# A change to a kernel

A Trainium2 kernel in raw Bass. Each change is traced through the code before it is run; then its result is given, and at the end why.

## The inputs

From the reference program:

~~~python
D_MODEL = 2048
BATCH = 1
SEQ = 512
DEPTH = 1
CHUNK = 64
Q_BLOCK = 128
HEAD_DIM = 128
N_FOX_HEADS = 8
N_SB_HEADS = 8
D_FOX = N_FOX_HEADS * HEAD_DIM
D_SB = N_SB_HEADS * HEAD_DIM
D_MIX = D_FOX + D_SB
D_IN = 4 * D_FOX + 3 * D_SB + N_FOX_HEADS
N_KEYS = 128
N_EXPERTS = N_KEYS * N_KEYS
PEER_HEADS = 8
PEER_TOPK = 16
PEER_DKEY = 256
PEER_HALF = PEER_DKEY // 2
PEER_TOK_BLOCK = 128
EPS = 1e-6
kernel_name = "fox_stickbreak_peer_hybrid_block"
_drawn_inputs = setup_inputs
def setup_inputs(seed: int = 0) -> dict:
    key = jax.random.key(seed)
    ks = jax.random.split(key, 14)
    f32 = jnp.float32
    nrm = lambda k, shape, scale: jax.random.normal(k, shape, f32) * scale
    return {
        "x": jax.random.normal(ks[0], (BATCH, SEQ, D_MODEL), f32),
        "attn_norm_g": 1.0 + nrm(ks[1], (DEPTH, D_MODEL), 0.02),
        "w_in": nrm(ks[2], (DEPTH, D_MODEL, D_IN), D_MODEL ** -0.5),
        "b_forget": 3.0 + nrm(ks[3], (DEPTH, N_FOX_HEADS), 0.5),
        "q_norm_g": 1.0 + nrm(ks[4], (DEPTH, HEAD_DIM), 0.02),
        "k_norm_g": 1.0 + nrm(ks[5], (DEPTH, HEAD_DIM), 0.02),
        "w_out": nrm(ks[6], (DEPTH, D_MIX, D_MODEL), D_MIX ** -0.5),
        "ffn_norm_g": 1.0 + nrm(ks[7], (DEPTH, D_MODEL), 0.02),
        "w_peer_q": nrm(ks[8], (DEPTH, D_MODEL, PEER_HEADS * PEER_DKEY), D_MODEL ** -0.5),
        "peer_sub_keys": nrm(ks[9], (DEPTH, PEER_HEADS, 2, N_KEYS, PEER_HALF), PEER_HALF ** -0.5),
        "peer_u": nrm(ks[10], (DEPTH, N_EXPERTS, D_MODEL), D_MODEL ** -0.5),
        "peer_v": nrm(ks[11], (DEPTH, N_EXPERTS, D_MODEL), PEER_HEADS ** -0.5),
    }
def setup_inputs(seed=0):
    import zlib
    import numpy as np
    out = dict(_drawn_inputs(seed))
    spreads = {}
    factors = {'q_norm_g': 7.606, 'k_norm_g': 6.608}
    for name, (base, spread) in spreads.items():
        noise = np.random.default_rng([zlib.crc32(name.encode()), seed]).standard_normal(out[name].shape)
        drawn = base * np.exp(spread * noise) if base else spread * noise
        out[name] = __import__('jax').numpy.asarray(drawn.astype(out[name].dtype))
    for name, factor in factors.items():
        out[name] = (out[name] * factor).astype(out[name].dtype)
    return out
~~~

## The kernel

This version passes the check below. Parts that the changes do not touch are left out, as marked.

~~~python
from contextlib import ExitStack
import concourse.bass as bass
from concourse import mybir
F32 = mybir.dt.float32
F32R = mybir.dt.float32r
BF16 = mybir.dt.bfloat16
U32 = mybir.dt.uint32
ALU = mybir.AluOpType
ACT = mybir.ActivationFunctionType
AX = mybir.AxisListType
P = 128
T = 512
D = 2048
TB = T // P
KC = D // P
HD = 128
NFOX = 8
NSB = 8
HEADS = NFOX + NSB
PH = 8
TOPK = 16
NKEYS = 128
GRP = 4
NGRP = NKEYS // GRP
CH = D // 512
LAG = 9
DB = TB - 1
TD = DB * P
NMAIN = NGRP - LAG
GT = 32
NGC = TD // GT
SLOTS = PH * TOPK
TILES0, TILES = 6, 10
GM = 5
GTAIL = (2, 1)
G_TAIL0 = GM * NMAIN
EPS = 1e-6
SCALE = float(HD) ** -0.5
LOWEST = -3.0e38
MASKED = -1.0e30
N_FOX = 1
N_SB = N_FOX + 4 * NFOX
N_OUT = N_SB + 3 * NSB
N_PQ = N_OUT + CH * (HEADS // 4)
N_PRO = N_PQ + 2 * PH
N_MAIN = N_PRO + GRP * LAG
N_TAIL = N_MAIN + 2 * GRP * NMAIN
N_END = N_TAIL + GRP * LAG
assert TILES0 + DB * TILES == GRP * LAG
assert G_TAIL0 + (LAG // 2) * sum(GTAIL) + 1 == SLOTS
M_PQ = N_OUT
M_PRO = M_PQ + 2 * PH
M_MAIN = M_PRO + GRP * LAG
ROW_BUFS = 3
MAIN_SLOTS = [range(GM * g, GM * g + GM) for g in range(NMAIN)]
TAIL_SLOTS = []
# ... lines 57 to 59 left out
GROUP_SLOTS = MAIN_SLOTS + TAIL_SLOTS
TOPK_STEPS = 21
FOX_OFF = [P * i * (i + 1) // 2 for i in range(TB + 1)]
COL_OFF = [0]
for _j in range(TB):
    COL_OFF.append(COL_OFF[-1] + P * (TB - _j))
TRI = FOX_OFF[TB]
def build(nc, x, attn_g, w_in, b_forget, q_g, k_g, w_out, ffn_g, ffn_row, w_pq, sub_keys, u, v, u_rows,
          v_rows, out):
    ctx = ExitStack()
    with ctx:
        def sb(name, shape, dt=F32):
            return ctx.enter_context(nc.sbuf_tensor(name, shape, dt))
        def sem(name):
            return ctx.enter_context(nc.semaphore(name))
        score_dram = nc.dram_tensor("score_scratch", [TB, P, 2 * PH * NKEYS], F32, kind="Internal").ap()
        gate_dram = nc.dram_tensor("gate_scratch", [NGC, P, NKEYS * GT], F32, kind="Internal").ap()
        act_dram = nc.dram_tensor("act_scratch", [NKEYS, P, TD], F32, kind="Internal").ap()
# ... lines 78 to 84 left out
        gh = sb("gh", [P, GRP * TD], F32R)
        gl = sb("gl", [P, GRP * TD], F32R)
# ... lines 87 to 99 left out
        def at(o, n, parts=P):
            return arena[0:parts, o:o + n]
# ... lines 102 to 105 left out
        x_tok = at(9616, D)
        q_raw, k_raw, q_sq, k_sq, qn, kn, vT, gT, vtok = (at(512 * i, 512) for i in range(9))
        prob = at(4608, TRI)
        probT = at(4608 + TRI, TRI)
        sp_ = at(4608 + 2 * TRI, TRI)
        o_ = 4608 + 3 * TRI
        cl = at(o_, 512, 64)
        cr = at(o_ + 512, 512, 64)
        csum = at(o_ + 1024, 512, PH)
        neg_ones = at(9984, P)
        neg_tri = at(9984 + P, P)
        strict = at(9984 + 2 * P, P)
        o_ = 9984 + 3 * P
        ident_b = at(o_, P // 2).bitcast(BF16)
# ... lines 120 to 123 left out
        flog = at(4608 + 512, 512, PH)
# ... lines 125 to 130 left out
        o_ = 6144
# ... lines 132 to 147 left out
        banks = [ctx.enter_context(nc.psum_tensor(f"bank{b}", [P, 512], F32)) for b in range(8)]
        gemm_bank = [banks[4], banks[5]]
        CHUNK_BANKS = [[banks[6], banks[7], banks[4], banks[5]], banks[0:4]]
        GATE_BANKS = [banks[6], banks[7], banks[3], banks[1]]
        DENSE_BANKS = [[banks[6], banks[7], banks[3]], banks[0:3]]
        score_dram_j = score_dram.rearrange("b p (j n) -> j p b n", n=NKEYS)
        gate_groups = gate_dram.rearrange("c p (g n) -> g p c n", n=GRP * GT)
        act_groups = act_dram.rearrange("(g e) p t -> g p e t", e=GRP)
        x_loaded = sem("x_loaded")
        const_loaded = sem("const_loaded")
        const_base = sem("const_base")
        const_ready = sem("const_ready")
        raw_loaded = [sem(f"raw_loaded{s}") for s in range(2)]
        hi_done = sem("hi_done")
        lo_done = sem("lo_done")
        unit_done = sem("unit_done")
        freed = [sem(f"gemm_freed{s}") for s in range(2)]
        sumsq_done = sem("sumsq_done")
        root_done = sem("root_done")
# ... lines 167 to 174 left out
        csum_done = sem("csum_done")
# ... lines 176 to 180 left out
        c_ready = sem("c_ready")
# ... lines 182 to 191 left out
        gate_step = sem("gate_step")
        mixed_done = sem("mixed_done")
        zt_done = sem("zt_done")
        abs_done = sem("abs_done")
        ln_step = sem("ln_step")
        sp_done = sem("sp_done")
        tri_done = sem("tri_done")
        at_done = sem("at_done")
        chunk_done = sem("chunk_done")
        chunk_out = sem("chunk_out")
        keys_loaded = sem("keys_loaded")
        score_done = sem("score_done")
        score_out = sem("score_out")
# ... lines 205 to 233 left out
        def load(sp, k, src, i=0, stride=0):
            s = k % 2
            if isinstance(i, int) and k + stride * i < 2:
                pass
            else:
                sp.wait_ge(lo_done, k - 1 + stride * i)
            sp.dma_start(raw[s][:], src).then_inc(raw_loaded[s], 16)
        def split_hi(act, k, i=0, stride=0):
            s = k % 2
            act.wait_ge(raw_loaded[s], 16 * (k // 2 + 1) + 8 * stride * i)
            if not (isinstance(i, int) and k + stride * i < 2):
                act.wait_ge(unit_done, k - 1 + stride * i)
            nc.scalar.activation(wh[s][:], raw[s][:], ACT.Copy).then_inc(hi_done, 1)
        def split_lo(pool, k, i=0, stride=0):
            s = k % 2
            pool.wait_ge(hi_done, k + 1 + stride * i)
            nc.gpsimd.tensor_tensor(wl[s][:], raw[s][:], wh[s][:].bitcast(F32),
                                    ALU.subtract).then_inc(lo_done, 1)
        def gemm(pe, k, m, i=0, stride=0, mstride=0, width=T, between=None):
            s, b = k % 2, m % 2
            w_h = wh[s][:].rearrange("p (c e) -> p c e", e=P)
# ... lines 255 to 286 left out
        def add_chunk(dve, k, done, c, set_, i=0, stride=0, dstride=0):
            for tb, bank in enumerate(set_):
                if tb < len(set_) - 1:
                    dve.wait_ge(chunk_done, done + tb + 1 + dstride * i)
                else:
                    dve.wait_ge(unit_done, k + 1 + stride * i)
                dst = acc[:, tb, c * 512:(c + 1) * 512] if isinstance(c, int) else \
                    acc[:, tb, bass.ds(c * 512, 512)]
                nc.vector.tensor_tensor(dst, bank[:], dst, ALU.add).then_inc(chunk_out, 1)
        def norm_act(act, z):
            def root(tb):
                r = TB * z + tb
                if z == 0:
                    act.wait_ge(x_loaded, 16 * TB)
                if r:
                    act.wait_ge(sumsq_done, r)
                nc.scalar.activation(squares, acc[:, tb, :], ACT.Square,
                                     accum_out=stat[:, tb:tb + 1]).then_inc(sumsq_done, 1)
                act.wait_ge(sumsq_done, r + 1)
                nc.scalar.activation(stat[:, 4 + tb:5 + tb], stat[:, tb:tb + 1], ACT.Sqrt,
                                     bias=eps[:, 0:1], scale=1.0 / D).then_inc(root_done, 1)
# ... lines 308 to 315 left out
        def norm_hi(act, z, tb):
            for a in range(4):
                g = 16 * z + 4 * tb + a
                act.wait_ge(gained, g + 1)
                nc.scalar.activation(xh[:, 4 * a:4 * a + 4, tb * P:(tb + 1) * P],
                                     scaled[g % 2].rearrange("p (c t) -> p c t", c=4),
                                     ACT.Copy).then_inc(xh_done, 1)
        def norm_dve(dve, z):
            def scale_rows(tb):
                r = TB * z + tb
                dve.wait_ge(root_done, r + 1)
                nc.vector.reciprocal(stat[:, 8 + tb:9 + tb], stat[:, 4 + tb:5 + tb]).then_inc(inv_done, 1)
                dve.wait_ge(inv_done, r + 1)
                if tb >= 2:
                    dve.wait_ge(turned, 16 * z + 4 * (tb - 1))
                nc.vector.tensor_scalar(rows[tb % 2], acc[:, tb, :], stat[:, 8 + tb:9 + tb], None,
                                        ALU.mult).then_inc(row_scaled, 1)
            def gain(n):
                g = 16 * z + n
                dve.wait_ge(turned, g + 1)
                if g >= 2:
                    dve.wait_ge(xl_done, g - 1)
                nc.vector.tensor_tensor(
                    scaled[g % 2].rearrange("p (c t) -> p c t", c=4),
                    banks[n % 8][:].rearrange("p (c t) -> p c t", c=4),
                    gains[:, z, 4 * (n % 4):4 * (n % 4) + 4].unsqueeze(2).broadcast_to([P, 4, P]),
                    ALU.mult).then_inc(gained, 1)
            def rest(n):
                g, a, tb = 16 * z + n, n % 4, n // 4
                dve.wait_ge(xh_done, g + 1)
                nc.vector.tensor_tensor(
                    xl[:, 4 * a:4 * a + 4, tb * P:(tb + 1) * P],
                    scaled[g % 2].rearrange("p (c t) -> p c t", c=4),
                    xh[:, 4 * a:4 * a + 4, tb * P:(tb + 1) * P].bitcast(F32),
                    ALU.subtract).then_inc(xl_done, 1)
# ... lines 351 to 372 left out
        def zero(n):
            return isinstance(n, int) and n <= 0
        def turn_of(r, j, second):
            return 2 * GROUP_SLOTS[r].start + second * len(GROUP_SLOTS[r]) + j
        def wait_from(eng, s, n):
            if not zero(n):
                eng.wait_ge(s, n)
        def evacuated(eng, m, i=0, ms=0):
            eng.wait_ge(freed[m % 2], m // 2 + 1 + (ms // 2) * i)
        def fox_at(buf, i):
            return buf[:, FOX_OFF[i]:FOX_OFF[i + 1]]
        def col_at(buf, j):
            return buf[:, COL_OFF[j]:COL_OFF[j + 1]]
        def mixed_at(h):
            if isinstance(h, int):
                return mixed[:, h * T:(h + 1) * T]
            return mixed[:, bass.ds(h * T, T)]
# ... lines 390 to 418 left out
            def store_scores(j0, i=0):
                j = j0 + 2 * i
                sp.wait_ge(score_out, j + 1)
                sp.dma_start(score_dram_j[j], s_out[j0 % 2].rearrange("p (b n) -> p b n", b=TB)
                             ).then_inc(score_stored[j0 % 2], 16)
# ... lines 424 to 435 left out
            def store_h(et, m, slot, i=0, ms=0):
                evacuated(sp, m, i, ms)
                sp.dma_start(act_dram[et], h_out[slot]).then_inc(h_stored[slot], 16)
# ... lines 439 to 465 left out
            def load_acts(g):
                for s in range(2):
                    sp.wait_ge(h_stored[s], g * 32 + 48)
                sp.dma_start(h_grp.rearrange("p (e t) -> p e t", e=GRP), act_groups[g]).then_inc(grp_loaded, 16)
            def load_gates(g):
                sp.dma_start(g_grp.rearrange("p (c n) -> p c n", c=NGC), gate_groups[g]).then_inc(grp_loaded, 16)
            def load_group(g):
                load_acts(g)
                load_gates(g)
# ... lines 475 to 500 left out
            def tail_sp(i, r):
                sp.wait_ge(w_lo, i * 8 + 4 * (NMAIN + r + 1))
                load_group(i * 2 + (NMAIN + 1 + r))
                for c in range(CH):
                    load(sp, N_TAIL + 4 * r + c + 2, v[i * 8 + (4 * NMAIN + 4 * r + c + 2)], i, 8)
# ... lines 506 to 519 left out
        def _(pool):
            nc.gpsimd.memset(ones[:], 1.0)
            nc.gpsimd.memset(neg_ones, -1.0)
            nc.gpsimd.memset(ident[:], 0.0)
            nc.gpsimd.memset(fox_mask, 0.0)
            nc.gpsimd.memset(eps[:], EPS)
            nc.gpsimd.memset(cl, 0.0)
            nc.gpsimd.memset(cr, 0.0).then_inc(const_base, 1)
            pool.wait_ge(const_base, 1)
            nc.gpsimd.memset(cl[32:40], -1.0)
            nc.gpsimd.memset(cr[0:PH], 1.0).then_inc(const_base, 1)
            pool.wait_ge(const_base, 2)
            nc.gpsimd.iota(iota128[:], [[1, P]], base=0, channel_multiplier=0,
                           allow_small_or_imprecise_dtypes=True)
            nc.gpsimd.iota(iota16[:], [[1, TOPK]], base=0, channel_multiplier=0,
                           allow_small_or_imprecise_dtypes=True)
            nc.gpsimd.affine_select(out=neg_tri, in_=neg_ones, compare_op=ALU.is_ge, fill=0.0,
                                    base=0, pattern=[[-1, P]], channel_multiplier=1)
            nc.gpsimd.affine_select(out=strict, in_=ones[:], compare_op=ALU.is_gt, fill=0.0,
                                    base=0, pattern=[[1, P]], channel_multiplier=-1)
            nc.gpsimd.affine_select(out=sb_mask, in_=fox_mask, compare_op=ALU.is_gt, fill=MASKED,
                                    base=0, pattern=[[1, P]], channel_multiplier=-1)
            nc.gpsimd.affine_select(out=ident[:], in_=ident[:], compare_op=ALU.not_equal, fill=1.0,
                                    base=0, pattern=[[-1, P]], channel_multiplier=1).then_inc(const_base, 1)
            pool.wait_ge(const_base, 3)
            nc.gpsimd.affine_select(out=fox_mask, in_=fox_mask, compare_op=ALU.is_ge, fill=MASKED,
                                    base=0, pattern=[[-1, P]], channel_multiplier=1)
            nc.gpsimd.tensor_copy(ident_b, ident[:]).then_inc(const_ready, 1)
            with pool.Fori(0, N_PRO // 2) as i:
                split_lo(pool, 0, i, 2)
                split_lo(pool, 1, i, 2)
            split_lo(pool, N_PRO - 1)
            split_lo(pool, N_PRO)
            with pool.Fori(0, (N_MAIN - N_PRO) // 2) as i:
                split_lo(pool, N_PRO + 1, i, 2)
                split_lo(pool, N_PRO + 2, i, 2)
            pool.wait_ge(gate_stored, 16 * NGC + 16)
            pool.wait_ge(chosen_done, 1)
            def gather(table, slot, n):
                if n >= ROW_BUFS:
                    pool.wait_ge(gather_used, n - ROW_BUFS + 1)
                nc.gpsimd.indirect_dma_start(
                    out=rows_g[n % ROW_BUFS], out_offset=None, in_=table,
                    in_offset=bass.IndirectOffsetOnAxis(ap=g_idx[:, slot:slot + 1], axis=0)
                ).then_inc(gathered[n % ROW_BUFS], 16)
# ... lines 565 to 570 left out
        def _(act):
# ... lines 572 to 574 left out
            def forget_act():
                evacuated(act, 0)
                nc.scalar.activation(ftmp, flog, ACT.Abs).then_inc(act_step, 1)
                act.wait_ge(act_step, 1)
                nc.scalar.activation(ftmp, ftmp, ACT.Exp, scale=-1.0).then_inc(act_step, 1)
                act.wait_ge(act_step, 2)
                nc.scalar.activation(ftmp, ftmp, ACT.Ln, bias=ones[0:PH, 0:1]).then_inc(act_step, 1)
            def gate_act(p):
                act.wait_ge(unit_done, p * 4 + 5)
                wait_from(act, mixed_done, p)
                nc.scalar.activation(gT, gemm_bank[0][:], ACT.Exp, scale=-1.0).then_inc(freed[0], 1)
            def exp_act(p):
                wait_from(act, pt_done, p * 4)
                for i in range(TB):
                    act.wait_ge(nmax_done, p * 4 + i + 1)
                    nc.scalar.activation(fox_at(prob, i), banks[i][:, 0:(i + 1) * P], ACT.Exp,
                                         bias=fox_stat[:, i:i + 1],
                                         accum_out=fox_stat[:, 4 + i:5 + i]).then_inc(exp_done, 1)
            def square_act(h, c):
                act.wait_ge(freed[(1 + c) % 2], h * 2 + (1 + c) // 2 + 1)
                wait_from(act, qk_normed, h * 2)
                nc.scalar.activation([q_sq, k_sq][c], [q_raw, k_raw][c], ACT.Square).then_inc(sq_done, 1)
            def value_act(k, i=0, stride=0):
                act.wait_ge(unit_done, k + 1 + stride * i)
                nc.scalar.activation(vT, gemm_bank[k % 2][:], ACT.Copy).then_inc(freed[k % 2], 1)
            def rms_act(h):
                for c, buf in enumerate((q_sq, k_sq)):
                    act.wait_ge(ss_done, h * 2 + c + 1)
                    nc.scalar.activation(buf, banks[c][:], ACT.Sqrt, bias=eps[:, 0:1],
                                         scale=1.0 / HD).then_inc(rms_done, 1)
# ... lines 605 to 623 left out
            def query_act(k, i=0):
                act.wait_ge(unit_done, k + 1 + 6 * i)
                nc.scalar.activation(qn, gemm_bank[k % 2][:], ACT.Copy, scale=SCALE).then_inc(freed[k % 2], 1)
            def softplus_act(s):
                for j in range(TB):
                    act.wait_ge(zt_done, s * 4 + j + 1)
                    nc.scalar.activation(col_at(prob, j), banks[j][:, 0:(TB - j) * P],
                                         ACT.Abs).then_inc(abs_done, 1)
                act.wait_ge(abs_done, s * 4 + 4)
                nc.scalar.activation(prob, prob, ACT.Exp, scale=-1.0).then_inc(ln_step, 1)
                act.wait_ge(ln_step, s * 2 + 1)
                nc.scalar.activation(prob, prob, ACT.Ln, bias=ones[:, 0:1]).then_inc(ln_step, 1)
            def weight_act(s):
                for j in range(TB):
                    act.wait_ge(tri_done, s * 4 + j + 1)
                    nc.scalar.activation(col_at(probT, j), banks[j][:, 0:(TB - j) * P],
                                         ACT.Exp).then_inc(at_done, 1)
            def stick_pair_act(i, peeled):
                for r in range(2):
# ... lines 643 to 665 left out
            def mix_split(k):
                act.wait_ge(mixed_done, 4 * k + 4)
                nc.scalar.activation(xh[:, 4 * k:4 * k + 4, :].rearrange("p a b -> p (a b)"),
                                     mixed[:, k * D:(k + 1) * D], ACT.Copy).then_inc(mix_hi, 1)
            mix_split(0)
            weight_act(NSB - 1)
# ... lines 672 to 678 left out
            def query_out(k, m, i=0):
                act.wait_ge(unit_done, k + 1 + 2 * i)
                nc.scalar.activation(qp[(m - M_PQ) % 2], gemm_bank[m % 2][:],
                                     ACT.Copy).then_inc(freed[m % 2], 1)
            def query_slot(j, i, first):
                if not first:
                    act.wait_ge(score_done, 2 * i + j - 1)
                query_out(N_PQ + j, M_PQ + j, i)
# ... lines 687 to 695 left out
            def gelu_act(k, m, slot, et, i=0, ks=0, ets=0):
                act.wait_ge(unit_done, k + 1 + ks * i)
                act.wait_ge(h_stored[slot], 16 + 8 * (et - slot) + 8 * ets * i)
                nc.scalar.activation(h_out[slot], gemm_bank[m % 2][:, 0:TD], ACT.Gelu).then_inc(freed[m % 2], 1)
            def weight_exp(n):
                act.wait_ge(diff_done, n)
                nc.scalar.activation(weight, weight, ACT.Exp).then_inc(gexp_done, 1)
# ... lines 703 to 707 left out
            with act.Fori(0, DB) as t:
                for j in range(TILES):
# ... lines 710 to 714 left out
                    if j >= TILES - 4:
                        q = j - (TILES - 4)
                        act.wait_ge(gate_stored, t * 64 + 16 * (q + 1))
                        for b in range(8 * q, 8 * q + 8):
                            act.wait_ge(gate_done, t * 32 + b + 3)
                            nc.scalar.activation(
                                gate_piece.rearrange("p (i t) -> p t i", t=GT)[:, 4 * (b % 8):4 * (b % 8) + 4],
                                GATE_BANKS[b % 4][:].rearrange("p (t i) -> p t i", t=4),
                                ACT.Copy).then_inc(gate_out, 1)
            et = GRP * LAG - 1
            gelu_act(N_MAIN - 1, M_MAIN - 1, et % 2, et)
            def dots_gelu(ns, q, i=0, qs=0):
                act.wait_ge(gather_used, q + qs * i)
                nc.scalar.activation(dots[:, 0:ns], dots[:, 0:ns], ACT.Gelu).then_inc(dots_act, 1)
            def tail_w_act(i, r, first=False):
                if not first:
                    act.wait_ge(unit_done, i * 8 + (N_TAIL + 4 * (r - 1)))
                for j in range(GRP):
                    act.wait_ge(w_gated, i * 8 + (NMAIN + r) * 4 + j + 1)
                    nc.scalar.activation(xh[:, 4 * (r % 2) + j, 0:TD], h_grp[:, j * TD:(j + 1) * TD],
                                         ACT.Copy).then_inc(w_hi, 1)
            def main_act(g, last):
                for k in range(8):
# ... lines 738 to 741 left out
                    for j in range(2 * k, 2 * k + 2) if k < 2 else ():
# ... lines 743 to 745 left out
                        nc.scalar.activation(gh[:, j * TD:(j + 1) * TD], h_grp[:, j * TD:(j + 1) * TD],
                                             ACT.Copy).then_inc(w_hi, 1)
                    if k == 4:
                        dots_gelu(GM, GM, g, 2 * GM)
# ... lines 750 to 768 left out
        def _(dve):
# ... lines 770 to 773 left out
            norm_dve(dve, 0)
            def copy_out(k, dst, i=0, stride=0):
                dve.wait_ge(unit_done, k + 1 + stride * i)
                nc.vector.tensor_copy(dst, gemm_bank[k % 2][:]).then_inc(freed[k % 2], 1)
            def max_dve(p):
                for i in range(TB):
                    dve.wait_ge(logits_done, p * 4 + i + 1)
                    nc.vector.tensor_reduce(fox_stat[:, i:i + 1], banks[i][:, 0:(i + 1) * P], AX.X, ALU.max,
                                            negate=True).then_inc(nmax_done, 1)
            def prob_dve(p):
                for i in range(TB):
                    dve.wait_ge(exp_done, p * 4 + i + 1)
                    nc.vector.reciprocal(fox_stat[:, 8 + i:9 + i],
                                         fox_stat[:, 4 + i:5 + i]).then_inc(rsum_inv, 1)
                for i in range(TB):
                    dve.wait_ge(rsum_inv, p * 4 + i + 1)
                    nc.vector.tensor_scalar(fox_at(prob, i), fox_at(prob, i), fox_stat[:, 8 + i:9 + i],
                                            None, ALU.mult).then_inc(prob_done, 1)
            def vtok_dve(a):
                dve.wait_ge(vt_done, a + 1)
                nc.vector.tensor_copy(vtok, banks[7][:]).then_inc(vtok_done, 1)
            def turned_dve(p):
                for j in range(TB):
                    dve.wait_ge(pt_done, p * 4 + j + 1)
                    nc.vector.tensor_copy(col_at(probT, j), banks[j][:, 0:(TB - j) * P]).then_inc(pt_out, 1)
            def gate_dve(p):
                dve.wait_ge(freed[0], p * 2 + 3)
                nc.vector.tensor_scalar(gT, gT, 1.0, None, ALU.add).then_inc(gate_step, 1)
                dve.wait_ge(gate_step, p * 2 + 1)
                nc.vector.reciprocal(gT, gT).then_inc(gate_step, 1)
                dve.wait_ge(gate_step, p * 2 + 2)
                dve.wait_ge(o_done, p + 1)
                nc.vector.tensor_tensor(mixed_at(p), banks[6][:], gT, ALU.mult).then_inc(mixed_done, 1)
            def decay_dve(h):
                wait_from(dve, logits_done, h * 4)
                pick = sel[:, h:h + 1] if isinstance(h, int) else sel[:, bass.ds(h, 1)]
                nc.vector.tensor_scalar(cl[0:PH], csum, pick, None, ALU.mult)
                nc.vector.tensor_scalar(cr[32:32 + PH], csum, pick, None, ALU.mult).then_inc(c_ready, 1)
            def rms_dve(h):
                for c, buf in enumerate((q_sq, k_sq)):
                    dve.wait_ge(rms_done, h * 2 + c + 1)
                    nc.vector.reciprocal(buf, buf).then_inc(rinv_done, 1)
                for c, (buf, src, dst) in enumerate(((q_sq, q_raw, qn), (k_sq, k_raw, kn))):
                    dve.wait_ge(rinv_done, h * 2 + c + 1)
                    nc.vector.scalar_tensor_tensor(out=dst, in0=src, scalar=qk_gain[:, 2 - c:3 - c], in1=buf,
                                                   op0=ALU.mult, op1=ALU.mult).then_inc(qk_normed, 1)
            def fox_dve(h, p):
                if p is not None:
                    max_dve(p)
                    prob_dve(p)
                else:
                    dve.wait_ge(unit_done, 1)
                    nc.vector.tensor_scalar(flog, gemm_bank[0][0:PH, :], bf[:, 0:1], None,
                                            ALU.add).then_inc(freed[0], 1)
                copy_out(1, q_raw, h, 4)
                if p is not None:
                    vtok_dve(p)
                copy_out(2, k_raw, h, 4)
                if p is not None:
                    turned_dve(p)
                    gate_dve(p)
                else:
                    dve.wait_ge(act_step, 3)
                    nc.vector.scalar_tensor_tensor(out=flog, in0=flog, scalar=0.0, in1=ftmp, op0=ALU.min,
                                                   op1=ALU.subtract).then_inc(dve_step, 1)
                    dve.wait_ge(dve_step, 1)
                    nc.vector.tensor_tensor_scan(csum, cr[0:PH], flog, 0.0, ALU.mult,
                                                 ALU.add).then_inc(csum_done, 1)
                    dve.wait_ge(csum_done, 1)
                decay_dve(h)
                rms_dve(h)
            fox_dve(0, None)
            fox_dve(1, 0)
            with dve.Fori(2, NFOX) as h:
                fox_dve(h, h - 1)
            def softplus_dve(s):
                dve.wait_ge(ln_step, s * 2 + 2)
                for j in range(TB):
                    nc.vector.scalar_tensor_tensor(out=col_at(sp_, j), in0=banks[j][:, 0:(TB - j) * P],
                                                   scalar=0.0, in1=col_at(prob, j), op0=ALU.max,
                                                   op1=ALU.add).then_inc(sp_done, 1)
                for j in range(TB):
                    dve.wait_ge(sp_done, s * 8 + j + 1)
                    diag = col_at(sp_, j)[:, 0:P]
                    nc.vector.tensor_tensor(diag, diag, strict, ALU.mult).then_inc(sp_done, 1)
            def mixed_dve(s):
                dve.wait_ge(o_done, s + (NFOX + 1))
                nc.vector.tensor_copy(mixed_at(s + NFOX), banks[6][:]).then_inc(mixed_done, 1)
            def stick_pair_dve(i, peeled):
                for r in range(2):
                    k = N_SB + 3 * r
                    s = i * 2 + r
# ... lines 866 to 882 left out
            def mix_rest(k):
                dve.wait_ge(mix_hi, k + 1)
                nc.vector.tensor_tensor(xl[:, 4 * k:4 * k + 4, :].rearrange("p a b -> p (a b)"),
                                        mixed[:, k * D:(k + 1) * D],
                                        xh[:, 4 * k:4 * k + 4, :].rearrange("p a b -> p (a b)").bitcast(F32),
                                        ALU.subtract).then_inc(mix_lo, 1)
            mix_rest(0)
            mixed_dve(NSB - 1)
# ... lines 891 to 900 left out
            dve.wait_ge(row_scaled, 2 * TB)
            nc.vector.tensor_tensor(x_tok, rows[1], gain_row, ALU.mult).then_inc(xtok_done, 1)
            nc.vector.memset(stat[:, 13:14], 0.0).then_inc(gate_out, len(GATE_BANKS))
            nc.vector.memset(stat[:, 14:15], 0.0).then_inc(gate_done, 2)
            def score_out_dve(j, i=0):
                dve.wait_ge(score_done, i * 2 + j + 1)
                if not isinstance(i, int):
                    dve.wait_ge(score_stored[j], i * 16)
                nc.vector.tensor_copy(s_out[j], banks[j][:]).then_inc(score_out, 1)
            score_out_dve(0)
            score_out_dve(1)
            with dve.Fori(1, PH) as i:
                score_out_dve(0, i)
                score_out_dve(1, i)
            def choice_dve(nth, t=None):
                count = [0]
                def step(ins):
                    count[0] += 1
                    ins.then_inc(topk_step, 1)
                    dve.wait_ge(topk_step, nth * TOPK_STEPS + count[0])
                halves = [(h, c) for h in range(PH) for c in range(2)]
                def s_of(h, c):
                    return s_cur[:, (2 * h + c) * NKEYS:(2 * h + c + 1) * NKEYS]
# ... lines 924 to 956 left out
                nc.vector.tensor_tensor(weight_h, best_h, best_h[:, :, 0:1].broadcast_to([P, PH, TOPK]),
                                        ALU.subtract).then_inc(diff_done, 1)
                nc.vector.tensor_scalar(pos2[:, 0:128], pos, 4, None, ALU.logical_shift_right)
                nc.vector.tensor_scalar(pos2[:, 128:256], pos, 15, None, ALU.bitwise_and)
# ... lines 961 to 1007 left out
            def gate_mult(g):
                dve.wait_ge(grp_loaded, g * 32 + 32)
                for j in range(GRP):
                    mine = h_grp[:, j * TD:(j + 1) * TD].rearrange("p (c t) -> p c t", c=NGC)
                    nc.vector.tensor_tensor(
                        mine, mine, g_grp.rearrange("p (c e t) -> p c e t", c=NGC, e=GRP)[:, :, j, :],
                        ALU.mult).then_inc(w_gated, 1)
            def gate_rest(g, hi_of, lo_of):
                for j in range(GRP):
                    dve.wait_ge(w_hi, g * 4 + j + 1)
                    nc.vector.tensor_tensor(lo_of(j), h_grp[:, j * TD:(j + 1) * TD], hi_of(j).bitcast(F32),
                                            ALU.subtract).then_inc(w_lo, 1)
            def lo(k):
                dve.wait_ge(hi_done, k + 1)
                nc.vector.tensor_tensor(wl[k % 2][:], raw[k % 2][:], wh[k % 2][:].bitcast(F32),
                                        ALU.subtract).then_inc(lo_done, 1)
            def dot(r, j):
                n = turn_of(r, j, False)
                b = n % ROW_BUFS
                dve.wait_ge(gathered[b], 16 * (n // ROW_BUFS + 1))
                nc.vector.tensor_tensor_reduce(out=rows_g[b], in0=rows_g[b], in1=x_tok, scale=1.0,
                                               scalar=0.0, op0=ALU.mult, op1=ALU.add,
                                               accum_out=dots[:, j:j + 1]).then_inc(gather_used, 1)
            def coefs(r):
                slots_r = GROUP_SLOTS[r]
                ns = len(slots_r)
                dve.wait_ge(dots_act, r + 1)
                nc.vector.tensor_tensor(dots[:, GM:GM + ns], dots[:, 0:ns], g_wt[:, slots_r.start:slots_r.stop],
                                        ALU.mult).then_inc(coef_done, 1)
            def add_row(r, j):
                n = turn_of(r, j, True)
                b = n % ROW_BUFS
                dve.wait_ge(gathered[b], 16 * (n // ROW_BUFS + 1))
                if j == 0:
                    dve.wait_ge(coef_done, r + 1)
                if n:
                    dve.wait_ge(gather_used, n)
                nc.vector.scalar_tensor_tensor(out=acc[:, DB, :], in0=rows_g[b],
                                               scalar=dots[:, GM + j:GM + j + 1], in1=acc[:, DB, :],
                                               op0=ALU.mult, op1=ALU.add).then_inc(gather_used, 1)
            dve.wait_ge(chosen_done, 1)
            dve.wait_ge(gwt_done, 1)
            def main_chunk(g, c):
                add_chunk(dve, N_MAIN + 8 * g + GRP + c, 12 + 8 * g + 2 * c, c, DENSE_BANKS[c % 2])
            def main_lo(g, k):
                lo(N_MAIN + 8 * g + k)
            def main_rest(g):
                gate_rest(g, lambda j: gh[:, j * TD:(j + 1) * TD], lambda j: gl[:, j * TD:(j + 1) * TD])
            def tail_rest(r):
                b = 4 * (r % 2)
                gate_rest(NMAIN + r, lambda j: xh[:, b + j, 0:TD], lambda j: xl[:, b + j, 0:TD])
# ... lines 1059 to 1091 left out
            def tail_chunk(r, c):
                add_chunk(dve, N_TAIL + 4 * r + c, 12 + 8 * (NMAIN + r) + 2 * c, c, DENSE_BANKS[c % 2])
# ... lines 1094 to 1123 left out
        def _(pe):
# ... lines 1125 to 1128 left out
            def sumsq_pe(h):
                for c, buf in enumerate((q_sq, k_sq)):
                    pe.wait_ge(sq_done, h * 2 + c + 1)
                    if c == 0:
                        wait_from(pe, pt_out, h * 4)
                    nc.tensor.matmul(banks[c][:], ones[:], buf, start=True, stop=True).then_inc(ss_done, 1)
            def logits_pe(p):
                pe.wait_ge(qk_normed, p * 2 + 2)
                pe.wait_ge(c_ready, p + 1)
                for i in range(TB):
                    n = (i + 1) * P
                    qs = slice(i * P, n)
                    nc.tensor.matmul(banks[i][:, 0:n], qn[:, qs], kn[:, 0:n], start=True, stop=False)
                    nc.tensor.matmul(banks[i][:, 0:n], cl[0:32 + PH, qs], cr[0:32 + PH, 0:n],
                                     start=False, stop=False)
                    nc.tensor.matmul(banks[i][:, qs], ident_b, fox_mask, start=False,
                                     stop=True).then_inc(logits_done, 1)
            def vturn_pe(a, k, i=0, stride=0):
                evacuated(pe, k, i, stride)
                wait_from(pe, vtok_done, a)
                for j in range(TB):
                    mm = nc.tensor.transpose(banks[7][:, j * P:(j + 1) * P], vT[:, j * P:(j + 1) * P], ident[:])
                mm.then_inc(vt_done, 1)
            def pturn_pe(p):
                pe.wait_ge(prob_done, p * 4 + 4)
                for j in range(TB):
                    for i in range(j, TB):
                        mm = nc.tensor.transpose(banks[j][:, (i - j) * P:(i - j + 1) * P],
                                                 fox_at(prob, i)[:, j * P:(j + 1) * P], ident[:])
                    mm.then_inc(pt_done, 1)
            def out_pe(a, ready, n):
                pe.wait_ge(ready, n)
                pe.wait_ge(vtok_done, a + 1)
                wait_from(pe, mixed_done, a)
                for j in range(TB):
                    mm = nc.tensor.matmul(banks[6][:, j * P:T], vtok[:, j * P:(j + 1) * P], col_at(probT, j),
                                          start=(j == 0), stop=(j == TB - 1))
                mm.then_inc(o_done, 1)
# ... lines 1167 to 1184 left out
            def z_pe(s, k, i=0):
                evacuated(pe, k, i, 6)
                evacuated(pe, k + 1, i, 6)
                if isinstance(s, int) and s == 0:
                    pe.wait_ge(pt_out, 4 * NFOX)
                else:
                    pe.wait_ge(at_done, s * 4)
                for j in range(TB):
                    nc.tensor.matmul(banks[j][:, 0:(TB - j) * P], kn[:, j * P:(j + 1) * P], qn[:, j * P:T],
                                     start=True, stop=True).then_inc(zt_done, 1)
            def tri_pe(s):
                pe.wait_ge(sp_done, s * 8 + 8)
                for j in range(TB):
                    nc.tensor.matmul(banks[j][:, 0:(TB - j) * P], neg_tri, col_at(sp_, j), start=False,
                                     stop=False, skip_group_check=True)
                    for l in range(j + 1, TB):
                        nc.tensor.matmul(banks[j][:, (l - j) * P:(TB - j) * P], neg_ones, col_at(sp_, l),
                                         start=False, stop=False, skip_group_check=True)
                    nc.tensor.matmul(banks[j][:, 0:P], ident_b, sb_mask, start=False, stop=True,
                                     skip_group_check=True).then_inc(tri_done, 1)
            def stick_pair_pe(i, peeled):
                for r in range(2):
                    k = N_SB + 3 * r
                    s = i * 2 + r
                    if peeled and r == 0:
                        logits_pe(NFOX - 1)
                        gemm(pe, k, k)
                        vturn_pe(NFOX - 1, 3, NFOX - 1, 4)
                        pturn_pe(NFOX - 1)
                        gemm(pe, k + 1, k + 1)
                        out_pe(NFOX - 1, pt_out, 4 * NFOX)
                        gemm(pe, k + 2, k + 2)
                    else:
                        z_pe(s - 1, k - 3, i)
                        gemm(pe, k, k, i, 6, 6)
                        vturn_pe(s + (NFOX - 1), k - 1, i, 6)
                        tri_pe(s - 1)
                        gemm(pe, k + 1, k + 1, i, 6, 6)
                        out_pe(s + (NFOX - 1), at_done, s * 4)
                        gemm(pe, k + 2, k + 2, i, 6, 6)
# ... lines 1225 to 1240 left out
            def score_pe(j, i=0):
                evacuated(pe, M_PQ + j, i, 2)
                wait_from(pe, score_out, i * 2 + (j - 1))
                b = j % 2
                for tb in range(TB):
                    n = i * 2 + j
                    mm = nc.tensor.matmul(banks[b][:, tb * P:(tb + 1) * P], qp[b][:, tb * P:(tb + 1) * P],
                                          keysT[:, n, :], start=True, stop=True)
                mm.then_inc(score_done, 1)
# ... lines 1250 to 1263 left out
            def gate_batch(t, b):
                pe.wait_ge(hot_done, t * 32 + b + 1)
                pe.wait_ge(gate_out, t * 32 + b + 1)
                for n in range(4):
                    mm = nc.tensor.matmul(GATE_BANKS[b % 4][:, n * P:(n + 1) * P],
                                          gh[:, (b % 2) * 512 + n * P:(b % 2) * 512 + (n + 1) * P].bitcast(F32),
                                          hot_gate[b % 2][:, n * P:(n + 1) * P], start=True, stop=True)
                mm.then_inc(gate_done, 1)
            with pe.Fori(0, DB) as t:
                for j in range(TILES):
                    q = j - (TILES - 4)
                    if q == 0:
# ... lines 1276 to 1278 left out
                        mm.then_inc(slots_turned, 1)
                    def between(part):
                        for b in ((), (), (0,), (1,), (2,), (3,), (4, 5), (6, 7))[part]:
                            gate_batch(t, 8 * q + b)
# ... lines 1283 to 1285 left out
            def v_chunk(k, d, c, a_hi, a_lo, i, stride, dstride):
                chunk_unit(pe, k, DENSE_BANKS[c % 2], True, True, a_hi, a_lo,
                           lambda tb: pe.wait_ge(chunk_out, 19 + 3 * d + tb + 3 * dstride * i), i, stride)
# ... lines 1289 to 1295 left out
            def tail_pe(i, r):
                pe.wait_ge(w_lo, i * 8 + 4 * (NMAIN + r + 1))
                w = 4 * (r % 2)
                for c in range(CH):
                    v_chunk(N_TAIL + 4 * r + c, 4 * (NMAIN + r) + c, c, lambda e: xh[:, w + e, 0:TD],
                            lambda e: xl[:, w + e, 0:TD], i, 8, 8)
# ... lines 1302 to 1305 left out
_INS = ["x", "attn_g", "w_in", "b_forget", "q_g", "k_g", "w_out", "ffn_g", "ffn_row", "w_pq",
        "sub_keys", "u", "v", "u_rows", "v_rows"]
def kernel(x, attn_norm_g, w_in, b_forget, q_norm_g, k_norm_g, w_out, ffn_norm_g, w_peer_q,
# ... lines 1309 to 1312 left out
    def arr(a):
        return np.asarray(a)
    def units(w):
        return np.ascontiguousarray(w.reshape(KC, P, -1, P).transpose(2, 1, 0, 3)).reshape(-1, P, D)
# ... lines 1317 to 1323 left out
    data = {
        "x": arr(x)[0],
        "attn_g": np.ascontiguousarray(arr(attn_norm_g)[0].reshape(KC, P).T),
        "w_in": units(wi[:, np.concatenate(cols)]),
        "b_forget": arr(b_forget)[0].reshape(PH, 1),
        "q_g": arr(q_norm_g)[0].reshape(P, 1),
# ... lines 1330 to 1345 left out
    for name in _INS:
        a = np.ascontiguousarray(data[name])
        arrays[f"in_{name}"] = a
        args.append(nc.dram_tensor(f"in_{name}", a.shape, mybir.dt.from_np(a.dtype), kind="ExternalInput").ap())
    args.append(nc.dram_tensor("out_y", (T, D), F32, kind="ExternalOutput").ap())
# ... lines 1351 to 1355 left out
~~~

## The check

Each version is built for the chip and then run in the instruction-level simulator with its race detector on. The run must end, and the outputs must be finite and agree with the reference within bounds. A version can fail by a data race, a semaphore race, a deadlock, NaN or inf, wrong values, a read of memory that it has not written, or a refusal by the build. The simulator fills memory that was never written with NaN and refuses most reads of bytes that still belong to an earlier tile.

## Change 1, to the kernel above

~~~diff
--- before.py
+++ after.py
@@ -64,6 +64,8 @@
 for _j in range(TB):
     COL_OFF.append(COL_OFF[-1] + P * (TB - _j))
 TRI = FOX_OFF[TB]
+SPLIT_COLS = TB - 1
+SP_COLS = COL_OFF[SPLIT_COLS]
 def build(nc, x, attn_g, w_in, b_forget, q_g, k_g, w_out, ffn_g, ffn_row, w_pq, sub_keys, u, v, u_rows,
           v_rows, out):
     ctx = ExitStack()
@@ -109,8 +111,15 @@
         probT = at(4608 + TRI, TRI)
         sp_ = at(4608 + 2 * TRI, TRI)
         o_ = 4608 + 3 * TRI
-        cl = at(o_, 512, 64)
-        cr = at(o_ + 512, 512, 64)
+        zeros = at(o_, 512)
+        minus = at(o_ + 512, 512)
+        cl = gh[0:96 + PH, 0:512]
+        cr = gh[0:96 + PH, 512:1024]
+        sp_hi = gh[:, 0:SP_COLS]
+        sp_lo = gl[:, 0:SP_COLS]
+        neg_tri_r = gl[:, SP_COLS:SP_COLS + P]
+        neg_ones_r = gl[:, SP_COLS + P:SP_COLS + 2 * P]
+        csum_hi = at(10576, 512, PH).bitcast(F32R)
         csum = at(o_ + 1024, 512, PH)
         neg_ones = at(9984, P)
         neg_tri = at(9984 + P, P)
@@ -157,6 +166,7 @@
         const_loaded = sem("const_loaded")
         const_base = sem("const_base")
         const_ready = sem("const_ready")
+        decay_ready = sem("decay_ready")
         raw_loaded = [sem(f"raw_loaded{s}") for s in range(2)]
         hi_done = sem("hi_done")
         lo_done = sem("lo_done")
@@ -195,6 +205,8 @@
         abs_done = sem("abs_done")
         ln_step = sem("ln_step")
         sp_done = sem("sp_done")
+        sp_hi_done = sem("sp_hi_done")
+        sp_lo_done = sem("sp_lo_done")
         tri_done = sem("tri_done")
         at_done = sem("at_done")
         chunk_done = sem("chunk_done")
@@ -523,12 +535,9 @@
             nc.gpsimd.memset(ident[:], 0.0)
             nc.gpsimd.memset(fox_mask, 0.0)
             nc.gpsimd.memset(eps[:], EPS)
-            nc.gpsimd.memset(cl, 0.0)
-            nc.gpsimd.memset(cr, 0.0).then_inc(const_base, 1)
+            nc.gpsimd.memset(minus, -1.0)
+            nc.gpsimd.memset(zeros, 0.0).then_inc(const_base, 1)
             pool.wait_ge(const_base, 1)
-            nc.gpsimd.memset(cl[32:40], -1.0)
-            nc.gpsimd.memset(cr[0:PH], 1.0).then_inc(const_base, 1)
-            pool.wait_ge(const_base, 2)
             nc.gpsimd.iota(iota128[:], [[1, P]], base=0, channel_multiplier=0,
                            allow_small_or_imprecise_dtypes=True)
             nc.gpsimd.iota(iota16[:], [[1, TOPK]], base=0, channel_multiplier=0,
@@ -541,10 +550,21 @@
                                     base=0, pattern=[[1, P]], channel_multiplier=-1)
             nc.gpsimd.affine_select(out=ident[:], in_=ident[:], compare_op=ALU.not_equal, fill=1.0,
                                     base=0, pattern=[[-1, P]], channel_multiplier=1).then_inc(const_base, 1)
-            pool.wait_ge(const_base, 3)
+            pool.wait_ge(const_base, 2)
             nc.gpsimd.affine_select(out=fox_mask, in_=fox_mask, compare_op=ALU.is_ge, fill=MASKED,
                                     base=0, pattern=[[-1, P]], channel_multiplier=1)
             nc.gpsimd.tensor_copy(ident_b, ident[:]).then_inc(const_ready, 1)
+            nc.gpsimd.tensor_copy(neg_tri_r, neg_tri).then_inc(decay_ready, 1)
+            nc.gpsimd.tensor_copy(neg_ones_r, neg_ones).then_inc(decay_ready, 1)
+            nc.gpsimd.tensor_copy(cl, zeros[0:96 + PH])
+            nc.gpsimd.tensor_copy(cr, zeros[0:96 + PH]).then_inc(const_base, 1)
+            pool.wait_ge(const_base, 3)
+            for q in (32, 96):
+                nc.gpsimd.tensor_copy(cl[q:q + PH], minus[q:q + PH]).then_inc(decay_ready, 1)
+            for q in (0, 64):
+                nc.gpsimd.tensor_scalar(cr[q:q + PH], minus[q:q + PH], -1.0, None,
+                                        ALU.mult).then_inc(decay_ready, 1)
+            pool.wait_ge(decay_ready, 6)
             with pool.Fori(0, N_PRO // 2) as i:
                 split_lo(pool, 0, i, 2)
                 split_lo(pool, 1, i, 2)
@@ -633,6 +653,9 @@
                 nc.scalar.activation(prob, prob, ACT.Exp, scale=-1.0).then_inc(ln_step, 1)
                 act.wait_ge(ln_step, s * 2 + 1)
                 nc.scalar.activation(prob, prob, ACT.Ln, bias=ones[:, 0:1]).then_inc(ln_step, 1)
+                for j in range(SPLIT_COLS):
+                    act.wait_ge(sp_done, s * 8 + 2 * j + 2)
+                    nc.scalar.activation(col_at(sp_hi, j), col_at(sp_, j), ACT.Copy).then_inc(sp_hi_done, 1)
             def weight_act(s):
                 for j in range(TB):
                     act.wait_ge(tri_done, s * 4 + j + 1)
@@ -807,8 +830,10 @@
             def decay_dve(h):
                 wait_from(dve, logits_done, h * 4)
                 pick = sel[:, h:h + 1] if isinstance(h, int) else sel[:, bass.ds(h, 1)]
-                nc.vector.tensor_scalar(cl[0:PH], csum, pick, None, ALU.mult)
-                nc.vector.tensor_scalar(cr[32:32 + PH], csum, pick, None, ALU.mult).then_inc(c_ready, 1)
+                nc.vector.tensor_scalar(cl[0:PH], csum_hi.bitcast(F32), pick, None, ALU.mult)
+                nc.vector.tensor_scalar(cl[64:64 + PH], csum, pick, None, ALU.mult)
+                nc.vector.tensor_scalar(cr[32:32 + PH], csum_hi.bitcast(F32), pick, None, ALU.mult)
+                nc.vector.tensor_scalar(cr[96:96 + PH], csum, pick, None, ALU.mult).then_inc(c_ready, 1)
             def rms_dve(h):
                 for c, buf in enumerate((q_sq, k_sq)):
                     dve.wait_ge(rms_done, h * 2 + c + 1)
@@ -833,13 +858,18 @@
                     turned_dve(p)
                     gate_dve(p)
                 else:
+                    dve.wait_ge(decay_ready, 6)
                     dve.wait_ge(act_step, 3)
                     nc.vector.scalar_tensor_tensor(out=flog, in0=flog, scalar=0.0, in1=ftmp, op0=ALU.min,
                                                    op1=ALU.subtract).then_inc(dve_step, 1)
                     dve.wait_ge(dve_step, 1)
-                    nc.vector.tensor_tensor_scan(csum, cr[0:PH], flog, 0.0, ALU.mult,
+                    nc.vector.tensor_tensor_scan(csum, cr[0:PH].bitcast(F32), flog, 0.0, ALU.mult,
                                                  ALU.add).then_inc(csum_done, 1)
                     dve.wait_ge(csum_done, 1)
+                    nc.vector.tensor_copy(csum_hi, csum).then_inc(csum_done, 1)
+                    dve.wait_ge(csum_done, 2)
+                    nc.vector.tensor_tensor(csum, csum, csum_hi.bitcast(F32), ALU.subtract).then_inc(csum_done, 1)
+                    dve.wait_ge(csum_done, 3)
                 decay_dve(h)
                 rms_dve(h)
             fox_dve(0, None)
@@ -852,10 +882,13 @@
                     nc.vector.scalar_tensor_tensor(out=col_at(sp_, j), in0=banks[j][:, 0:(TB - j) * P],
                                                    scalar=0.0, in1=col_at(prob, j), op0=ALU.max,
                                                    op1=ALU.add).then_inc(sp_done, 1)
-                for j in range(TB):
-                    dve.wait_ge(sp_done, s * 8 + j + 1)
+                    dve.wait_ge(sp_done, s * 8 + 2 * j + 1)
                     diag = col_at(sp_, j)[:, 0:P]
                     nc.vector.tensor_tensor(diag, diag, strict, ALU.mult).then_inc(sp_done, 1)
+                for j in range(SPLIT_COLS):
+                    dve.wait_ge(sp_hi_done, s * SPLIT_COLS + j + 1)
+                    nc.vector.tensor_tensor(col_at(sp_lo, j), col_at(sp_, j), col_at(sp_hi, j).bitcast(F32),
+                                            ALU.subtract).then_inc(sp_lo_done, 1)
             def mixed_dve(s):
                 dve.wait_ge(o_done, s + (NFOX + 1))
                 nc.vector.tensor_copy(mixed_at(s + NFOX), banks[6][:]).then_inc(mixed_done, 1)
@@ -1139,8 +1172,7 @@
                     n = (i + 1) * P
                     qs = slice(i * P, n)
                     nc.tensor.matmul(banks[i][:, 0:n], qn[:, qs], kn[:, 0:n], start=True, stop=False)
-                    nc.tensor.matmul(banks[i][:, 0:n], cl[0:32 + PH, qs], cr[0:32 + PH, 0:n],
-                                     start=False, stop=False)
+                    nc.tensor.matmul(banks[i][:, 0:n], cl[:, qs], cr[:, 0:n], start=False, stop=False)
                     nc.tensor.matmul(banks[i][:, qs], ident_b, fox_mask, start=False,
                                      stop=True).then_inc(logits_done, 1)
             def vturn_pe(a, k, i=0, stride=0):
@@ -1194,12 +1226,20 @@
                                      start=True, stop=True).then_inc(zt_done, 1)
             def tri_pe(s):
                 pe.wait_ge(sp_done, s * 8 + 8)
+                pe.wait_ge(sp_lo_done, s * SPLIT_COLS + SPLIT_COLS)
+                pe.wait_ge(decay_ready, 6)
+                def suffix(j, l):
+                    dst = banks[j][:, (l - j) * P:(TB - j) * P]
+                    if l < SPLIT_COLS:
+                        for part in (sp_hi, sp_lo):
+                            nc.tensor.matmul(dst, neg_tri_r if l == j else neg_ones_r, col_at(part, l),
+                                             start=False, stop=False, skip_group_check=True)
+                    else:
+                        nc.tensor.matmul(dst, neg_tri if l == j else neg_ones, col_at(sp_, l), start=False, stop=False,
+                                         skip_group_check=True)
                 for j in range(TB):
-                    nc.tensor.matmul(banks[j][:, 0:(TB - j) * P], neg_tri, col_at(sp_, j), start=False,
-                                     stop=False, skip_group_check=True)
-                    for l in range(j + 1, TB):
-                        nc.tensor.matmul(banks[j][:, (l - j) * P:(TB - j) * P], neg_ones, col_at(sp_, l),
-                                         start=False, stop=False, skip_group_check=True)
+                    for l in range(j, TB):
+                        suffix(j, l)
                     nc.tensor.matmul(banks[j][:, 0:P], ident_b, sb_mask, start=False, stop=True,
                                      skip_group_check=True).then_inc(tri_done, 1)
             def stick_pair_pe(i, peeled):
~~~

### Trace

1. The hunks in order.
 - Constants: SPLIT_COLS = 3, SP_COLS = COL_OFF[3].
 - Arena: `zeros` and `minus` take the old `cl`/`cr` words. `cl`, `cr`, `sp_hi` move into `gh`; `sp_lo`, `neg_tri_r`, `neg_ones_r` into `gl`; `csum_hi` is placed at 10576.
 - Semaphores `decay_ready`, `sp_hi_done`, `sp_lo_done`.
 - Pool prologue: memsets changed, `const_base` renumbered, copies into `gh`/`gl`, six `decay_ready` increments.
 - ACT `softplus_act`: three high copies.
 - DVE `decay_dve`: four writes. `fox_dve`: split of `csum`. `softplus_dve`: interleaved masks and three low parts.
 - PE: `logits_pe` operands, `tri_pe` waits and `suffix`.

2. Sizes. COL_OFF is 0, 512, 896, 1152, 1280, so SP_COLS = 1152. `gh` and `gl` have GRP * TD = 4 * 384 = 1536 words. `neg_tri_r` is 1152..1280 and `neg_ones_r` 1280..1408 of `gl`, inside it and clear of `sp_lo`. `cl` is 0..512 and `cr` 512..1024 of `gh`, on 104 partitions; both overlap `sp_hi`, taken up in step 7.
 In the arena TRI = 1280, so o_ = 8448: `zeros` 8448..8960, `minus` 8960..9472, `csum` 9472..9984, then the constants from 9984. `ident_b` ends at 10432. Two bf16 masks of 128 columns would end at 10560. `csum_hi` is 10576..11088. The definitions on the left-out arena lines cannot be checked; `x_tok` (9616..11664) covers the range, and it is written by DVE only after the second norm, long after `decay_dve(7)`. No printed live buffer meets `csum_hi`.

3. Pool prologue. Do the renumbered counts still close? `zeros` brings `const_base` to 1, the `ident` select to 2, the `cr` copy to 3. `pool.wait_ge(const_base, 2)` stands before `fox_mask` is rewritten and before `ident_b`, `neg_tri_r` and `neg_ones_r` read their sources. `neg_tri` comes from a select issued before the `ident` select that carries the increment. The Trainium skill warns that consecutive Pool instructions are no barrier between the Q7 cores, but `pool.wait_ge(const_base, 2)` stands between the writes of these sources and the copies. `cl` and `cr` are zeroed, wait 3 follows, and only then are rows 32, 96 of `cl` and 0, 64 of `cr` filled. Increments of `decay_ready`: 1 + 1 + 2 + 2 = 6, equal to the value in all its waits. Any waits on `const_base` by other engines lie on left-out lines; none is printed.

4. Legality of the F32R operands. Each F32R matmul operand of this change has its bytes produced under that type. `cl`/`cr` come from `tensor_copy` and `tensor_scalar` to F32R views; `sp_hi` from ACT Copy; `sp_lo` from DVE subtract; `neg_tri_r`/`neg_ones_r` from Pool copies. Raw memsets into `cl` are gone. Elementwise reads use `.bitcast(F32)`: `csum_hi`, `sp_hi`, `cr[0:PH]` in the scan. Start partitions are 0, 32, 64, 96, with 8 rows, so the last row is 103. Both sides of each new matmul are F32R: `cl` with `cr`, `neg_tri_r` or `neg_ones_r` with a part.

5. Decay arithmetic. Contraction rows 0..7: csum_hi * pick times 1; 32..39: -1 times csum_hi * pick; 64..71: csum_lo * pick times 1; 96..103: -1 times csum_lo * pick. All other rows are zero. The sum is c[query] - c[key] in two parts, as before. `tensor_tensor_scan` reads `cr[0:PH]` = (-1)(-1) = 1, after `dve.wait_ge(decay_ready, 6)`. `csum_done` goes 1, 2, 3 with a wait after each, so the copy reads the finished scan, and the in-place subtract the finished copy. `pick` selects one head with the output scaled by it; a 0 or 1 leaves the high part exact.

6. Can a `decay_dve` write hit a matmul still reading `cl`? For h = 1 `wait_from(dve, logits_done, 4)` covers logits of head 0; for h = 7 the value is 28. The increment sits on the last matmul of each i, and the skill says matmuls complete in program order. For h = 0 the zero wait is skipped, but no logits exist yet and `decay_ready` 6 orders Pool's fills. `c_ready` is on the fourth write of the in-order DVE queue. Closed.

7. `sp_hi` over `cl`/`cr`. The last read of `cl` is `logits_pe(NFOX - 1)` in the peeled step. `z_pe(0)` waits `pt_out` 32, which follows the probabilities of head 7, hence `logits_done` 32. ACT's high copy waits `sp_done`, which DVE issues after `ln_step`, after `abs_done`, after `zt_done`. So the overwrite follows every read, and no `decay_dve` comes later, the Fox loop being over on DVE.

8. Softplus counts. For s, j: first write brings `sp_done` to 8s+2j+1, the mask waits for it and brings 8s+2j+2. ACT waits 8s+2j+2: s = 0 gives 2, 4, 6; s = 3 gives 26, 28, 30; s = 7 gives 58, 60, 62. `tri_pe` still waits 8s+8. DVE waits `sp_hi_done` 3s+1..3s+3; PE waits `sp_lo_done` 3s+3, 24 at the end. Reuse: `sp_hi` of s+1 is written after `zt_done` of s+1, and `z_pe(s+1)` waits `at_done` 4(s+1), which follows every `tri_done` of s. `sp_` itself is rewritten after `ln_step` of s+1, on the same chain; DVE already waited for ACT's copies, so ACT's reads are past too.

9. Does the ACT to DVE round trip form a cycle? ACT, inside `softplus_act(s)`, now blocks on `softplus_dve(s)`, whose first wait is `ln_step`, already given by ACT. DVE then waits for ACT's copies, which need only masks issued earlier on DVE. A cycle needs DVE to have, ahead of `softplus_dve(s)`, a wait fed by ACT after `softplus_act(s)`. The orders in `stick_pair_act` and `stick_pair_dve` are partly left out. On PE, the gemm of value unit k-1 precedes `z_pe`, so `value_act` can run ahead of softplus; `tri_pe` precedes the gemm of k+1, so that key copy lies after softplus. After the loop ACT prints `mix_split(0)` then `weight_act(NSB - 1)`, and DVE `mix_rest(0)` then `mixed_dve`. Nothing printed shows a cycle.

10. `tri_pe` shapes. Destination width (TB - l) * P equals the width of `col_at(part, l)`. j = 0, l = 0: 512, `neg_tri_r`, high and low; l = 1: bank columns 128..512, 384 wide; l = 3: columns 384..512, F32 `neg_ones`. j = 2: l = 2 256 wide, l = 3 128 wide. j = 3: F32 `neg_tri` on `sp_` column 3. Every old term is present once, split or whole, with `start=False` onto the scores as before. DVE's reads of `banks[j]` are done by `sp_done` 8s+8, so PE does not meet a reader in a bank. Both constants are ordered by `decay_ready` 6.

11. Later users of `gh` and `gl` are the gate phase and the main loop. Their printed reads follow the second norm, itself behind the output projection that needs the last `tri_pe`. An earlier use of `gh` or `gl` would lie on left-out lines; none is printed.

12. Weighing. No printed line leads to a failure. The riskiest access is ACT's `sp_hi` write over `cl`/`cr`, closed by `act.wait_ge(sp_done, s * 8 + 2 * j + 2)` through `zt_done`. What remains uncertain is the left-out order in the stick pairs and the arena around 10576. The forecast is a pass.

Verdict before the run: it passes the check (chance of passing: 80 in 100).

### Result

The version passed the check. It also gave the right result on a Trainium2 chip.

## Why change 1 passed

A near version failed with a data race:

~~~text
RaceCondition: Serialization hazard (Pool instruction with Q7 core 0 reading SBUF partitions 32-47 then Pool instruction with Q7 core 2 reading SBUF partitions 32-47): the earlier instruction is Pool instruction #25 and engine Pool is only synchronized with Pool instructions through #24 when the current instruction issues; two Q7 cores both reading, or both writing, the same 16 SBUF partitions at the same time can corrupt data and hang the Pool engine (seen on trn2 hardware). Make the Pool engine wait for the earlier instruction's completion before it issues the current one.
Earlier instruction:
[cut]
~~~

From that version to this one:

~~~diff
--- before.py
+++ after.py
@@ -565,4 +565,5 @@
                 nc.gpsimd.tensor_scalar(cr[q:q + PH], minus[q:q + PH], -1.0, None,
                                         ALU.mult).then_inc(decay_ready, 1)
+            pool.wait_ge(decay_ready, 6)
             with pool.Fori(0, N_PRO // 2) as i:
                 split_lo(pool, 0, i, 2)
~~~

The riskiest place is the end of the Pool prologue. For q = 32, `nc.gpsimd.tensor_copy(cl[q:q + PH], minus[q:q + PH])` starts at partition 32, so Q7 core 0 reads rows 32 to 39. After the other three fills, the next Pool work is `split_lo`, which reads `raw[s][:]` and `wh[s][:]` over all 128 partitions from start 0, so core 2 serves 32 to 47. The Trainium skill says consecutive Pool instructions are no barrier between the cores. `split_lo` itself waits only on `hi_done`, which ACT raises and which says nothing about the copy.

`pool.wait_ge(decay_ready, 6)` closes it. The two constant copies, the two `cl` fills and the two `cr` fills give exactly six increments.

The near version differs by that one line. Its message names core 0, then core 2, both reading partitions 32-47, and Pool synchronized only through #24. Instruction #25 is likely the `cl` fill at q = 32, and the current one likely the first `split_lo`; the text is cut. The deciding rule, two cores on the same 16 partitions, comes from the message. In the starting kernel, `nc.gpsimd.memset(cl[32:40], -1.0)` was followed by `pool.wait_ge(const_base, 2)`, which this change removes.

The trace in hindsight. The forecast was right. Step 3 decided the Pool prologue: it recounted the six `decay_ready` increments and matched them to the waits. It never asked what Pool's own wait before `split_lo` protects, though the fills start at 32, 64 and 96, so the real danger was closed only in passing. Step 12 names the `sp_hi` write over `cl`/`cr` as the riskiest access instead. Steps 2, 9 and 11 rested partly on left-out lines: the arena after 10560, the stick-pair order and earlier users of `gh` and `gl`. The passing run settles these doubts for the simulator, and the separate chip result was also right.

To carry over. When a change adds Pool instructions whose operands start at a partition other than 0, check that Pool waits for their completion before a Pool instruction whose different start gives the same 16 partitions to another core.
